# A change to a kernel

A Trainium2 kernel in raw Bass. Each change is traced through the code before it is run; then its result is given, and at the end why.

## The inputs

From the reference program:

~~~python
D_MODEL = 1024
BATCH = 1
SEQ = 256
DEPTH = 1
ATTN_HEADS = 8
HEAD_DIM = 64
ATTN_WIDTH = ATTN_HEADS * HEAD_DIM
Q_BLOCK = 128
POOL_WINDOWS = (2, 4, 8, 16)
POOL_GROUPS = len(POOL_WINDOWS)
POOL_WIDTH = D_MODEL - ATTN_WIDTH
POOL_GROUP_DIM = POOL_WIDTH // POOL_GROUPS
IN_WIDTH = 3 * ATTN_WIDTH + ATTN_HEADS + POOL_WIDTH
N_EXPERT_GROUPS = 4
EXPERTS_PER_GROUP = 8
TOP_K_EXPERT = 2
D_EXPERT = 256
N_MOD = 6
EPS = 1e-6
NEG_INF = -1e30
FGATE_BIAS_INIT = 3.0
CHUNK = 64
SB_HEADS = 8
SB_HEAD_DIM = 64
SB_WIDTH = SB_HEADS * SB_HEAD_DIM
HG_HEADS = 4
HG_HEAD_DIM = 128
HG_WIDTH = HG_HEADS * HG_HEAD_DIM
N_BRANCH = 2
D_FF = 4 * D_MODEL
IN_COLS = 3 * SB_WIDTH + 4 * HG_WIDTH + N_BRANCH * D_MODEL
_drawn_inputs = setup_inputs
def setup_inputs(seed=0):
    out = dict(first_inputs(seed))
    for name, value in second_inputs(seed + 1).items():
        if name != "x":
            out[name + "_2"] = value
    return out
def setup_inputs(seed=0):
    import zlib
    import numpy as np
    out = dict(_drawn_inputs(seed))
    spreads = {}
    factors = {'norm_mix_g': 6.121,
     'norm_ffn_g': 4.22,
     'b_fgate': 47.405,
     'b_router_group': 8.0,
     'b_router_expert': 8.0,
     'b_gate_2': 6.14,
     'lb_logits_2': 3.237,
     'hg_norm_g_2': 3.585}
    for name, (base, spread) in spreads.items():
        noise = np.random.default_rng([zlib.crc32(name.encode()), seed]).standard_normal(out[name].shape)
        drawn = base * np.exp(spread * noise) if base else spread * noise
        out[name] = __import__('jax').numpy.asarray(drawn.astype(out[name].dtype))
    for name, factor in factors.items():
        out[name] = (out[name] * factor).astype(out[name].dtype)
    return out
~~~

## The kernel

This version passes the check below. Parts that the changes do not touch are left out, as marked.

~~~python
import concourse.bass as bass
from concourse import mybir
from contextlib import ExitStack, contextmanager
import numpy as np
D = 1024
NE = 32
LIM = 32
# ... lines 8 to 18 stand in the diff
    t = {}
    t["ident"] = (p == f)
# ... lines 21 to 25 left out
    t["negst"] = np.where(p < f, 0.0, -1e30)
    t["st01"] = (p < f)
# ... lines 28 to 33 stand in the diff
        h = 1 << l
        m.append((p // (2 * h) == f // (2 * h)) & (p % (2 * h) < h) & (f % (2 * h) >= h))
    t["hgm"] = np.concatenate(m, 1)
    t["reset"] = np.broadcast_to((np.arange(256) % 64 != 0), (128, 256))
    return np.ascontiguousarray(np.concatenate([np.asarray(t[n], np.float32) for n, _ in CONSTS], 1))
# ... lines 39 to 56 left out
    def last(self):
        return self.sem, self.n
class Uncounted:
    def then_inc(self, sem, n):
        return self
# ... lines 62 to 75 left out
def flat(x):
    return x.rearrange("p a b -> p (a b)")
def build(nc, a, out):
# ... lines 79 to 81 left out
    with root:
        def tensors(ctx):
            return lambda name, shape, dt=fp: ctx.enter_context(nc.sbuf_tensor(name, shape, dt))
# ... lines 85 to 89 left out
        raw = [sb(f"raw{i}", [128, 2048]) for i in range(NR)]
        halves = ExitStack()
        whi = [tensors(halves)(f"whi{i}", [128, 2048], fr) for i in range(NS)]
        wlo = [tensors(halves)(f"wlo{i}", [128, 2048], fr) for i in range(NS)]
        halves.close()
        raw += [sb(f"raw{NR + i}", [128, 2048]) for i in range(2 * NS)]
        cst = sb("cst", [128, NCONST])
        C, o_ = {}, 0
# ... lines 98 to 100 left out
        X = sb("X", [128, 2, 1024])
        GT = sb("GT", [128, 2048])
        GTM, GTF = GT[:, 0:1024], GT[:, 1024:2048]
        both = ExitStack()
        XH = tensors(both)("XH", [128, 8, 256], fr)
        XL = tensors(both)("XL", [128, 8, 256], fr)
# ... lines 107 to 111 left out
        XT = sb("XT", [128, 8, 256])
        cc = sb("cc", [128, 8])
        ce = sb("ce", [128, 8])
        cact = sb("cact", [128, 8])
        gcol = sb("gcol", [128, 4, 8])
        badc = sb("badc", [128, 48])
        mcol = sb("mcol", [128, 5, 8])
        acol = sb("acol", [128, 2, 8])
# ... lines 120 to 126 left out
        p1 = ExitStack()
# ... lines 128 to 142 stand in the diff
        lf = t1("lf", [128, 2, 8])
        lt = t1("lt", [128, 2, 8])
# ... lines 145 to 147 left out
        SEL = t1("SEL", [16, 8], fr)
        one = t1("one", [128, 128], fr)
# ... lines 150 to 156 stand in the diff
        p2 = ExitStack()
        t2 = tensors(p2)
# ... lines 159 to 237 left out
        w_in, w_out = a["w_in_t"], a["w_out_t"]
        pieces = []
        def ada(b, k):
# ... lines 241 to 251 stand in the diff
            if y < NE // 4:
                pieces += [("exp", a["w_exp"], 4 * y + s, k) for k in range(2) for s in range(4)]
            if y:
                pieces += [("exp", a["w_exp"], 4 * y - 4 + s, 2) for s in range(4)]
        E1 = len(pieces)
# ... lines 257 to 270 left out
        split_no = {}
# ... lines 272 to 285 stand in the diff
            in_slot[k] = i
# ... lines 287 to 293 stand in the diff
        raw_landed = [sem(f"raw_landed{i}") for i in range(len(ring))]
        small = {n: sem(f"ld_{n}") for n in ("c", "first", "cst", "later", "badc", "g", "x", "wf", "bfg", "bands", "pw", "psc", "gtf",
# ... lines 296 to 300 left out
        def counter(name):
            steps.append(Steps(sem(name)))
# ... lines 303 to 309 stand in the diff
        x_pe, x_act, x_dve = counter("x_pe"), counter("x_act"), counter("x_dve")
# ... lines 311 to 313 left out
        def at(name):
            if counting[0]:
                return Steps.count.get(name, (hi_made.sem, 1))
            return Steps.count[name]
        def landed(i):
            return raw_landed[slot[i]], 16 * use[i]
        def loaded(name):
            return small[name], 16
        cur = {}
        bank_of, holder = {}, {}
        class Banks:
            def __init__(self, ids):
                self.ids, self.k = ids, 0
            def take(self, e, name):
                k = self.ids[self.k % len(self.ids)]
                self.k += 1
                if k in holder:
                    e.wait_ge(*at(("read", holder[k])))
                holder[k] = name
                bank_of[name] = k
                return ps[k]
        def bank(name):
            return ps[bank_of.get(name, 0)]
        def mm(e, o, l, r, start, stop):
            return e.matmul(o, l, r, start=start, stop=stop, skip_group_check=True)
        def mm3(e, o, l, r, start, stop):
            mm(e, o, l[0], r[0], start, False)
            mm(e, o, l[0], r[1], False, False)
            return mm(e, o, l[1], r[0], False, stop)
# ... lines 343 to 348 left out
        def sp_load(e, upto):
            while cur["sp"] < min(upto, NP):
# ... lines 351 to 353 left out
                r = ring[slot[i]]
# ... lines 355 to 361 stand in the diff
                    e.dma_start(r, w[b, k, :, :]).then_inc(raw_landed[slot[i]], 16)
        def sp_small(e, name, dst, src):
            e.dma_start(dst, src).then_inc(small[name], 16)
        def act_pieces(e, upto):
            while cur["act"] < upto:
# ... lines 367 to 370 left out
                if kind == "w":
                    j = split_no[i]
                    e.wait_ge(*landed(i))
                    if E1 <= i < E1 + NS:
# ... lines 375 to 394 stand in the diff
                cur["pool"] += 1
# ... lines 396 to 400 left out
        def dve_pieces(e, upto):
            while cur["dve"] < upto:
                i = cur["dve"]
                cur["dve"] += 1
                kind, w, b, k = pieces[i]
# ... lines 406 to 411 stand in the diff
            if b >= 10:
                d = GTF[:, 512 * (b % 2):512 * (b % 2) + 512]
                e.wait_ge(*loaded("gtf"))
                e.tensor_tensor(d, d, p[:, :], ALU.add).then_inc(*mix_dve(("read", ("ada", b)), ("mod", b)))
            else:
                d = mcol[:, b // 2, 4 * (b % 2):4 * (b % 2) + 4]
                e.wait_ge(*loaded("badc"))
                e.tensor_tensor(d, p[:, 0:4], badc[:, 4 * b:4 * b + 4], ALU.add).then_inc(
                    *mix_dve(("read", ("ada", b)), ("mod", b)))
        def pe_rows(e, banks, b, k):
            i = ai[(b, k)]
            p = banks.take(e, ("ada_rows", b)) if k == 0 else bank(("ada_rows", b))
            e.wait_ge(*at("crep"))
            e.wait_ge(*landed(i))
# ... lines 426 to 442 stand in the diff
            e.wait_ge(*steps_.last())
            e.activation(rs[:, t:t + 1], ss[:, t:t + 1], ACT.Ln, bias=C["eps"], scale=1.0 / D).then_inc(*steps_())
            e.wait_ge(*steps_.last())
# ... lines 446 to 448 left out
            e.tensor_scalar(dst[:, t, :], X[:, t, :], rs[:, t:t + 1], None, ALU.mult).then_inc(*steps_((name, "xn", t)))
        def pe_turn(e, banks, src, q, steps_, name):
            p = banks.take(e, (name, q))
            for c in (2 * q, 2 * q + 1):
                for t in range(2):
                    if c == 0 and name != "x0":
                        e.wait_ge(*at((name, "xn", t)))
                    i = turn(e, p[:, 256 * (c % 2) + 128 * t:256 * (c % 2) + 128 * t + 128], src[:, t, 128 * c:128 * c + 128])
            i.then_inc(*steps_((name, "turned", q)))
        def dve_columns(e, acols, bcols, steps_, name, parts=True):
# ... lines 459 to 472 left out
        def dve_low(e, q, steps_, name):
            sl = slice(2 * q, 2 * q + 2)
            e.wait_ge(*at((name, "H", q)))
            e.tensor_tensor(XL[:, sl, :], XT[:, sl, :], XH[:, sl, :], ALU.subtract).then_inc(*steps_((name, "ready", q)))
        def act_high(e, steps_, name, qs=range(4)):
            for q in qs:
# ... lines 479 to 509 stand in the diff
                for n in (2 * q, 2 * q + 1):
# ... lines 511 to 522 left out
        def token_major(e, banks, j, xname, steps_, name, between=None):
# ... lines 524 to 537 left out
        def act_copy(e, dst, scale, steps_, name):
            for q in range(2):
                e.wait_ge(*at((name, "mm", q)))
                e.activation(flat(dst[:, 2 * q:2 * q + 2, :]), bank((name, q))[:, :], ACT.Copy, scale=scale).then_inc(
                    *steps_(("read", (name, q)), (name, "out", q)))
# ... lines 543 to 545 left out
        def sp_mixer(e):
            sp_small(e, "c", cc[:, :], a["c_t"])
            sp_small(e, "x", X[:, :, :], a["x"][0].rearrange("(t p) d -> p t d", p=128))
# ... lines 549 to 567 stand in the diff
            e.activation(ce[:, :], cc[:, :], ACT.Exp, scale=-1.0).then_inc(*mix_act("ce"))
            for t in range(2):
# ... lines 570 to 609 stand in the diff
            act_heads(e, 0)
# ... lines 611 to 623 left out
            for g in range(2, 4):
# ... lines 625 to 630 stand in the diff
            e.wait_ge(*at(("mx", h)))
            if h >= 4:
                e.wait_ge(*at(("p_turned", h - 4)))
            for t, n, o in ((0, 128, 0), (1, 256, 128)):
                e.activation(Sp[h % 4][:, o:o + n], p[:, o:o + n], ACT.Exp, bias=mxs[:, h, t:t + 1], scale=-1.0,
                             accum_out=sms[:, h, t:t + 1]).then_inc(*mix_act(*[("soft", h), ("read", ("sc", h))] if t else []))
        def act_xt(e, qs):
# ... lines 638 to 644 stand in the diff
            e.wait_ge(*at(("band", g)))
            e.activation(dT[:, g, :], bank(("band", g))[:, 0:256], ACT.Copy).then_inc(*mix_act(("read", ("band", g)), ("dT", g)))
# ... lines 647 to 655 left out
        def dve_mixer(e):
# ... lines 657 to 662 left out
            e.tensor_tensor(cact[:, :], cc[:, :], ce[:, :], ALU.mult).then_inc(*mix_dve("cact"))
            e.wait_ge(*mix_dve.last())
            e.tensor_copy(crep[:, :, :], cact[:, :].rearrange("p (a b) -> p a b", b=1).broadcast_to([128, 8, 32])).then_inc(
                *mix_dve("crep"))
# ... lines 667 to 707 stand in the diff
            e.tensor_copy(FR[:, 128:384], p[0:16, 0:256]).then_inc(*mix_dve(("read", "frow"), "FR"))
# ... lines 709 to 711 left out
            dve_scale_probs(e, 0)
# ... lines 713 to 736 stand in the diff
            dve_ada(e, 7)
            dve_cat(e, 2)
            for g in range(2):
# ... lines 740 to 747 stand in the diff
            e.wait_ge(*mix_dve.last())
            e.scalar_tensor_tensor(out=AF, in0=mcol[:, 4, :], scalar=1.0, in1=gcol[:, 1, :], op0=ALU.add, op1=ALU.mult).then_inc(
# ... lines 750 to 756 left out
            for n in range(8):
                e.wait_ge(*at(("mix_sum", n)))
                e.wait_ge(*at(("x0", "T", n // 2)))
# ... lines 760 to 782 stand in the diff
            e.tensor_reduce(mxs[:, h, 0:1], p[:, 0:128], AX.X, ALU.min).then_inc(*mix_dve())
            e.tensor_reduce(mxs[:, h, 1:2], p[:, 128:384], AX.X, ALU.min).then_inc(*mix_dve(("mx", h)))
# ... lines 785 to 800 left out
        def dve_pooled(e, g):
# ... lines 802 to 805 left out
            e.wait_ge(*at(("catH", 4 + g)))
# ... lines 807 to 843 stand in the diff
                    mm(e, o, C["ones"], lf[:, 0, :], True, False)
# ... lines 845 to 879 stand in the diff
            pe_band(e, rest, 0)
# ... lines 881 to 895 left out
            pe_values(e, rest, 3)
# ... lines 897 to 911 stand in the diff
                    for c in range(4):
                        pe_logits(e, c)
                if n == 7:
# ... lines 915 to 930 stand in the diff
        def pe_scores(e, banks, n):
            p = [banks.take(e, ("sc", 2 * n + r)) for r in range(2)]
            if n == 0:
# ... lines 934 to 937 left out
                e.wait_ge(*at("SEL"))
# ... lines 939 to 944 stand in the diff
                    rows_ = slice(64 * r, 64 * r + 64)
# ... lines 946 to 977 left out
        def pe_mix_part(e, n, kb):
# ... lines 979 to 992 left out
        def pe_back(e, n):
            e.wait_ge(*at(("x1", n)))
            for t in range(2):
                k = 4 + 2 * t + n // 4
                if n % 4 == 0:
                    if k in holder:
                        e.wait_ge(*at(("read", holder[k])))
                    holder[k] = ("acc", t)
                i = mm(e, ps[k][:, 128 * (n % 4):128 * (n % 4) + 128], XT[:, n, 128 * t:128 * t + 128], C["ident"], n % 4 == 0, False)
            i.then_inc(*mix_pe(("back", n)))
# ... lines 1003 to 1014 left out
        xi = {(pieces[i][2], pieces[i][3]): i for i in range(E0, E1)}
# ... lines 1016 to 1022 stand in the diff
        def act_moe(e):
# ... lines 1024 to 1033 left out
            for t in range(2):
# ... lines 1035 to 1042 stand in the diff
            e.activation(r2[4][:, :], r2[4][:, :], ACT.Exp).then_inc(*moe_act("ev_exp"))
# ... lines 1044 to 1158 left out
            e.tensor_copy(CN[:, :], p[:, 64:96]).then_inc(*step(("read", "rank")))
# ... lines 1160 to 1203 left out
        def pe_moe(e, banks):
# ... lines 1205 to 1210 left out
            mm(e, p[:, 64:96], C["ones"], MK[:, 1, :], False, True).then_inc(*moe_pe("ranked"))
# ... lines 1212 to 1220 stand in the diff
                    p = pe_gate_up(e, ub.take(e, ("gu", y)), y, 0)
# ... lines 1222 to 1668 left out
            e.tensor_scalar(NON, C["ones"], -1.0, None, ALU.mult).then_inc(*hyb_dve("non"))
# ... lines 1670 to 2001 left out
def kernel(**inputs):
# ... lines 2003 to 2006 left out
    def chunked(w):
        return w.reshape(w.shape[0] // 128, 128, w.shape[1]).transpose(1, 0, 2)
# ... lines 2009 to 2014 left out
    w_in = x["w_in"][0]
# ... lines 2016 to 2019 left out
    data = {
# ... lines 2021 to 2026 left out
# ... lines 2027 to 2035 stand in the diff
        "w_router": chunked(_np.concatenate([x["w_router_group"][0],
# ... lines 2037 to 2061 left out
~~~

## The check

Each version is built for the chip and then run in the instruction-level simulator with its race detector on. The run must end, and the outputs must be finite and agree with the reference within bounds. A version can fail by a data race, a semaphore race, a deadlock, NaN or inf, wrong values, a read of memory that it has not written, or a refusal by the build. The simulator fills memory that was never written with NaN and refuses most reads of bytes that still belong to an earlier tile.

## Change 1, to the kernel above

~~~diff
--- before.py
+++ after.py
@@ -8,11 +8,11 @@
 MORE = 64
 NR = 5
 NS = 4
-CONSTS = [("ident", 128), ("o32", 128), ("eps", 1), ("su", 128), ("ones", 128), ("neg", 256), ("maskA", 8),
+CONSTS = [("ident", 128), ("o32", 128), ("eps", 1), ("su", 128), ("ones", 128), ("neg", 256), ("maskA", 8), ("sel8", 8),
           ("iota1", 64), ("desc", 8), ("ui", 128), ("negst", 128), ("hgm", 1024), ("reset", 256), ("st01", 128)]
 NCONST = sum(n for _, n in CONSTS)
 NFIRST = 257
-NSOON = NFIRST + 520
+NSOON = NFIRST + 528
 def const_table():
     p = np.arange(128)[:, None]
     f = np.arange(128)[None, :]
@@ -28,6 +28,7 @@
     t["iota1"] = np.broadcast_to(np.arange(1, 65), (128, 64))
     t["desc"] = np.broadcast_to(np.arange(8, 0, -1), (128, 8))
     t["maskA"] = (p % 8 == np.arange(8)[None, :]) & (p < 16)
+    t["sel8"] = (p % 32 == np.arange(8)[None, :])
     t["eps"] = np.full((128, 1), 1e-6)
     m = [p == f]
     for l in range(7):
@@ -128,15 +129,22 @@
         t1 = tensors(p1)
         xn = t1("xn", [128, 2, 1024])
         bfg = t1("bfg", [128, 8])
-        wf = t1("wf", [128, 8, 8])
+        wf = t1("wf", [128, 8, 32])
         psc = t1("psc", [128, 4])
         crep = t1("crep", [128, 8, 32])
+        sooner = [ExitStack() for _ in range(3)]
+        early = [tensors(sooner[0])("early0", [128, 2048])]
+        sooner[0].close()
         qT = t1("qT", [128, 4, 256])
         kT = t1("kT", [128, 4, 256])
         vt = t1("vt", [128, 2, 512])
         ut = xn[:, 1, :].rearrange("p (a b) -> p a b", a=2)
+        early.append(tensors(sooner[1])("early1", [128, 2048]))
+        sooner[1].close()
         bands = t1("bands", [128, 4, 384])
         pw = t1("pw", [128, 4, 128])
+        early.append(tensors(sooner[2])("early2", [128, 2048]))
+        sooner[2].close()
         dT = t1("dT", [128, 4, 256])
         Sp = [t1(f"Sp{i}", [128, 384]) for i in range(4)]
         pT = [t1(f"pT{i}", [128, 384]) for i in range(2)] + [xn[:, 0, 384 * i:384 * i + 384] for i in range(2)]
@@ -150,7 +158,7 @@
         late = t1("late", [128, 384], fr)
         mxs = t1("mxs", [128, 8, 2])
         sms = t1("sms", [128, 8, 2])
-        acc = [t1(f"acc{i}", [128, 512]) for i in range(2)] + [flat(XT[:, 2 * i:2 * i + 2, :]) for i in range(2)]
+        acc = [t1(f"acc{i}", [128, 512]) for i in range(2)]
         p1.close()
         WR, WS = [GTM[:, 288 * i:288 * i + 288].rearrange("p (a b) -> p a b", a=8) for i in range(2)]
         RB, RS = GTM[:, 576:612], GTM[:, 612:648]
@@ -241,11 +249,14 @@
             return "ada", a["w_ada"], b, k
         def dense(w, b, k):
             return "w", w, b, k
-        pieces += [ada(0, 0), ada(0, 1), ada(2, 0), dense(w_in, 0, 0), ada(2, 1), dense(w_in, 1, 0), dense(w_in, 2, 0)]
-        pieces += [ada(1, 0), ada(1, 1), ada(3, 0), dense(w_in, 0, 1), ada(3, 1), dense(w_in, 1, 1)]
-        pieces += [dense(w_in, 2, 1), ada(4, 0), dense(w_in, 3, 0), ada(4, 1), dense(w_in, 3, 1), ada(5, 0), ada(5, 1)]
+        def quarter(v, f):
+            return "quarter", a["w_ada_q"], v, f
+        pieces += [quarter(0, 0), quarter(1, 0)] + [dense(w_in, b, 0) for b in range(3)]
+        pieces += [quarter(v, f) for f in (1, 2) for v in range(2)] + [dense(w_in, 0, 1), quarter(0, 3), quarter(1, 3)]
+        pieces += [dense(w_in, 1, 1), dense(w_in, 2, 1), ada(4, 0), dense(w_in, 3, 0), ada(4, 1), dense(w_in, 3, 1), ada(5, 0), ada(5, 1)]
         pieces += [dense(w_out, 0, 1), ada(6, 0), dense(w_out, 1, 1), ada(6, 1), ada(7, 0), ada(7, 1), ada(8, 0), ada(8, 1)]
         pieces += [dense(w_out, 0, 0), ada(9, 0), dense(w_out, 1, 0), ada(9, 1)] + [ada(b, k) for b in (10, 11) for k in range(2)]
+        qi = {(pieces[i][2], pieces[i][3]): i for i in range(len(pieces)) if pieces[i][0] == "quarter"}
         ai = {(pieces[i][2], pieces[i][3]): i for i in range(len(pieces)) if pieces[i][0] == "ada"}
         E0 = len(pieces)
         for y in range(NE // 4 + 1):
@@ -272,14 +283,21 @@
         for i in range(NP):
             if pieces[i][0] == "w":
                 split_no[i] = len(split_no)
-        ring = [r[:, :] for r in raw]
-        turns = [(E0 + k) % NR for k in range(NR)] + [NR + k + NS * h for k in range(NS) for h in range(2)] + [13, 14]
+        ring = [r[:, :] for r in raw] + [GT[:, :]] + [x[:, :] for x in early] + [flat(X[:, :, :])]
+        fixed = {qi[(0, 1)]: 15, qi[(1, 1)]: 16, qi[(0, 2)]: 17, qi[(1, 2)]: 18}
         slot, use, earlier, in_slot, last_exp = [], [], [], {}, {}
+        taken = 0
         for i in range(NP):
-            k = i % NR
+            if i == E0:
+                turns = [(taken + k) % NR for k in range(NR)] + [19] + [NR + k + NS * h for k in range(NS) for h in range(2)] + [13, 14]
             if pieces[i][0] == "exp":
-                k = turns[(i - E0) % 15 if i < E1 - 6 else i - E1 + 13]
+                k = turns[(i - E0) % 16]
                 last_exp[k] = i
+            elif i in fixed:
+                k = fixed[i]
+            else:
+                k = (taken if i < E0 else i) % NR
+                taken += 1
             earlier.append(in_slot.get(k))
             use.append(1 + slot.count(k))
             slot.append(k)
@@ -287,7 +305,7 @@
         def low_on_pool(i):
             j = split_no[i]
             if i < E0:
-                return j >= 8
+                return False
             if i < E1 + 20:
                 return i in (E1, E1 + 1, E1 + 4)
             return j % 3 == 0
@@ -303,7 +321,7 @@
             return steps[-1]
         hi_made = counter("hi_made")
         lo_dve, lo_pool = counter("lo_dve"), counter("lo_pool")
-        ada_pe, ada_act = counter("ada_pe"), counter("ada_act")
+        ada_pe, ada_act, ada_dve = counter("ada_pe"), counter("ada_act"), counter("ada_dve")
         mix_pe, mix_act, mix_dve = counter("mix_pe"), counter("mix_act"), counter("mix_dve")
         moe_pe, moe_act, moe_dve = counter("moe_pe"), counter("moe_act"), counter("moe_dve")
         rt_dve = counter("rt_dve")
@@ -355,7 +373,9 @@
                 if earlier[i] is not None:
                     e.wait_ge(*at(("freed", earlier[i])))
                 if kind == "exp":
-                    if slot[i] >= NR:
+                    if slot[i] == 19:
+                        e.wait_ge(*at(("x0", "turned", 3)))
+                    elif slot[i] >= NR:
                         e.wait_ge(*at(("wread", 8 + (slot[i] - NR) % NS if slot[i] < NR + 2 * NS else 11)))
                     e.dma_start(r, w[b, :, 2048 * k:2048 * k + 2048]).then_inc(raw_landed[slot[i]], 16)
                 else:
@@ -375,20 +395,28 @@
                         e.wait_ge(*at(("freed", last_exp[NR + j % NS])))
                     elif j >= NS:
                         e.wait_ge(*at(("wread", j - NS)))
-                    e.activation(whi[j % NS][:, :], r, ACT.Copy).then_inc(*hi_made(("hi", j)))
+                    for x in ([slice(0, 1024), slice(1024, 2048)] if j < 3 else [slice(0, 2048)]):
+                        e.activation(whi[j % NS][:, x], r[:, x], ACT.Copy).then_inc(*hi_made(("hi", j), ("hi", j, x.start // 1024)))
+        def act_quarter(e, f):
+            for v in range(2):
+                e.wait_ge(*at(("quarter", v, f)))
+                if f >= 2:
+                    e.wait_ge(*at(("quarter_read", f - 2)))
+                e.activation(acc[v][:, 256 * (f % 2):256 * (f % 2) + 256], bank(("quarter", v, f))[:, 0:256], ACT.Copy).then_inc(
+                    *ada_act(("read", ("quarter", v, f)), ("quarter_out", v, f)))
         def act_ada(e, b):
-            s = acc[b // 2 % 2 if b < 4 else b % 2 + 2 * (b >= 10)]
             e.wait_ge(*at(("ada_rows", b)))
-            if b not in (0, 2):
-                e.wait_ge(*at(("accread", b - 1 if b < 4 else (1, 3)[b % 2] if b < 6 else b - 2)))
-            e.activation(s[:, :], bank(("ada_rows", b))[:, :], ACT.Copy).then_inc(*ada_act(("read", ("ada_rows", b)), ("acc", b)))
+            e.wait_ge(*at(("accread", b - 2)))
+            e.activation(acc[b % 2][:, :], bank(("ada_rows", b))[:, :], ACT.Copy).then_inc(
+                *ada_act(("read", ("ada_rows", b)), ("acc", b)))
         def low_part(e, i, steps_):
             j = split_no[i]
-            e.wait_ge(*at(("hi", j)))
             if E1 <= i < E1 + NS:
                 e.wait_ge(*at(("freed", last_exp[NR + NS + j % NS])))
-            e.tensor_tensor(wlo[j % NS][:, :], ring[slot[i]], whi[j % NS][:, :], ALU.subtract).then_inc(
-                *steps_(("lo", j), ("freed", i)))
+            for x in ([slice(0, 1024), slice(1024, 2048)] if i < E0 else [slice(0, 2048)]):
+                e.wait_ge(*at(("hi", j, x.start // 1024) if j < 3 else ("hi", j)))
+                e.tensor_tensor(wlo[j % NS][:, x], ring[slot[i]][:, x], whi[j % NS][:, x], ALU.subtract).then_inc(
+                    *steps_(("lo", j, x.start // 1024), *[("lo", j), ("freed", i)] if x.stop == 2048 else []))
         def pool_pieces(e, upto):
             while cur["pool"] < upto:
                 i = cur["pool"]
@@ -406,6 +434,39 @@
                 r = ring[slot[i]]
                 if kind == "w" and not low_on_pool(i):
                     low_part(e, i, lo_dve)
+        def dve_products(e, b, k):
+            s, i = acc[b % 2], ai[(b, k)]
+            r = ring[slot[i]]
+            if k == 0:
+                e.wait_ge(*at(("quarter_read", 3)))
+            e.wait_ge(*landed(i))
+            for c in range(4):
+                x, m = r[:, 512 * c:512 * c + 512], cact[:, 4 * k + c:4 * k + c + 1]
+                if k + c == 0:
+                    x = e.tensor_scalar(s[:, :], x, m, None, ALU.mult)
+                else:
+                    e.wait_ge(*ada_dve.last())
+                    x = e.scalar_tensor_tensor(out=s[:, :], in0=x, scalar=m, in1=s[:, :], op0=ALU.mult, op1=ALU.add)
+                x.then_inc(*ada_dve(*[("freed", i)] if c == 3 else [], *[("acc", b)] if c == 3 and k else []))
+        def dve_quarter(e, f):
+            e.wait_ge(*at(("quarter_sum", f)))
+            e.wait_ge(*loaded("badc"))
+            e.tensor_tensor(mcol[:, 0:2, 2 * f:2 * f + 2], bank(("quarter_sum", f))[:, 0:4].rearrange("p (v c) -> p v c", v=2),
+                            badc[:, 0:16].rearrange("p (v c) -> p v c", v=2)[:, :, 2 * f:2 * f + 2], ALU.add).then_inc(
+                *mix_dve(("read", ("quarter_sum", f))))
+            s = slice(2 * f, 2 * f + 2)
+            e.wait_ge(*mix_dve.last())
+            e.wait_ge(*loaded("g"))
+            e.scalar_tensor_tensor(out=acol[:, 0, s], in0=mcol[:, 1, s], scalar=1.0, in1=gcol[:, 0, s],
+                                   op0=ALU.add, op1=ALU.mult).then_inc(*mix_dve())
+            e.wait_ge(*mix_dve.last())
+            if f == 0:
+                e.wait_ge(*at(("n1", "turned", 0)))
+            for c in (2 * f, 2 * f + 1):
+                src = XT[:, c, :] if f else bank(("n1", 0))[:, 256 * c:256 * c + 256]
+                e.tensor_scalar(XT[:, c, :], src, acol[:, 0, c:c + 1], mcol[:, 0, c:c + 1], ALU.mult, ALU.add).then_inc(
+                    *mix_dve(*[("n1", "T", f)] if c % 2 else [], *[("read", ("n1", 0))] if c == 1 else []))
+            dve_low(e, f, mix_dve, "n1")
         def dve_ada(e, b):
             p = bank(("ada", b))
             e.wait_ge(*at(("ada_sum", b)))
@@ -426,17 +487,36 @@
             for c in range(4):
                 x = mm(e, p[32 * c:32 * c + 32, :], crep[:, 4 * k + c, :], ring[slot[i]][:, 512 * c:512 * c + 512], k == 0, k == 1)
             x.then_inc(*ada_pe(("freed", i), *[("ada_rows", b)] if k else []))
+        def pe_quarter(e, banks, f):
+            for v in range(2):
+                i = qi[(v, f)]
+                p = banks.take(e, ("quarter", v, f))
+                e.wait_ge(*at("crep"))
+                e.wait_ge(*landed(i))
+                for c in range(8):
+                    x = mm(e, p[32 * (c % 4):32 * (c % 4) + 32, 0:256], crep[:, c, :], ring[slot[i]][:, 256 * c:256 * c + 256],
+                           c < 4, c >= 4)
+                x.then_inc(*ada_pe(("freed", i), ("quarter", v, f)))
+        def pe_quarter_sum(e, banks, f):
+            p = banks.take(e, ("quarter_sum", f))
+            e.wait_ge(*loaded("first"))
+            for v in range(2):
+                e.wait_ge(*at(("quarter_out", v, f)))
+                for q in range(2):
+                    o = 256 * (f % 2) + 128 * q
+                    x = mm(e, p[:, 2 * v + q:2 * v + q + 1], acc[v][:, o:o + 128], C["o32"][:, 0:1], v + q == 0, v + q == 2)
+            x.then_inc(*mix_pe(("quarter_sum", f), ("quarter_read", f)))
         def pe_ada(e, banks, b):
-            s = acc[b // 2 % 2 if b < 4 else b % 2 + 2 * (b >= 10)]
+            s, one_ = acc[b % 2], C["ones" if b < 6 else "o32"]
             p = banks.take(e, ("ada", b))
             e.wait_ge(*at(("acc", b)))
-            e.wait_ge(*loaded("first"))
+            e.wait_ge(*loaded("cst"))
             if b >= 10:
-                mm(e, p[:, :], C["o32"], s[:, :], True, True).then_inc(*mix_pe(("ada_sum", b), ("accread", b)))
+                mm(e, p[:, :], one_, s[:, :], True, True).then_inc(*mix_pe(("ada_sum", b), ("accread", b)))
             else:
                 for q in range(3):
-                    mm(e, p[:, q:q + 1], s[:, 128 * q:128 * q + 128], C["o32"][:, 0:1], q == 0, False)
-                mm(e, p[:, 3:4], s[:, 384:512], C["o32"][:, 0:1], False, True).then_inc(*mix_pe(("ada_sum", b), ("accread", b)))
+                    mm(e, p[:, q:q + 1], s[:, 128 * q:128 * q + 128], one_[:, 0:1], q == 0, False)
+                mm(e, p[:, 3:4], s[:, 384:512], one_[:, 0:1], False, True).then_inc(*mix_pe(("ada_sum", b), ("accread", b)))
         def act_stat(e, t, ready, steps_, name):
             e.wait_ge(*ready)
             e.activation(flat(XT[:, 4 * t:4 * t + 4, :]), X[:, t, :], ACT.Square, accum_out=ss[:, t:t + 1]).then_inc(*steps_())
@@ -479,31 +559,29 @@
                 sl = slice(2 * q, 2 * q + 2)
                 e.wait_ge(*at((name, "T", q)))
                 e.activation(XH[:, sl, :], XT[:, sl, :], ACT.Copy).then_inc(*steps_((name, "H", q)))
-        def feature_half(e, banks, j, half, name):
+        def feature_part(e, banks, j, cs, name):
             h, l = whi[j % NS], wlo[j % NS]
             for q in range(2):
-                p = bank((name, q)) if half else banks.take(e, (name, q))
+                p = bank((name, q)) if cs[0] else banks.take(e, (name, q))
                 for n in (2 * q, 2 * q + 1):
-                    for c in range(4):
+                    for c in cs:
                         if n == 0:
-                            e.wait_ge(*at(("n1", "ready", 2 * half + c // 2)))
-                            e.wait_ge(*at(("lo", j)))
-                        w = slice(512 * c + 128 * n, 512 * c + 128 * n + 128)
-                        i = mm3(e, p[:, 256 * (n % 2):256 * (n % 2) + 256], (h[:, w], l[:, w]),
-                                (XH[:, 4 * half + c, :], XL[:, 4 * half + c, :]), half == 0 and n % 2 == 0 and c == 0,
-                                half == 1 and c == 3)
-                i.then_inc(*mix_pe(*[(name, "mm", q)] if half else [], *[("wread", j)] if q else []))
-        def token_half(e, banks, j, half, name, t):
+                            e.wait_ge(*at(("n1", "ready", c // 2)))
+                            e.wait_ge(*at(("lo", j, c % 4 // 2)))
+                        w = slice(512 * (c % 4) + 128 * n, 512 * (c % 4) + 128 * n + 128)
+                        i = mm3(e, p[:, 256 * (n % 2):256 * (n % 2) + 256], (h[:, w], l[:, w]), (XH[:, c, :], XL[:, c, :]),
+                                c == 0 and n % 2 == 0, c == 7)
+                i.then_inc(*mix_pe(*[(name, "mm", q)] if c == 7 else [], *[("wread", j)] if q and c % 4 == 3 else []))
+        def token_part(e, banks, j, cs, name, t):
             h, l = whi[j % NS], wlo[j % NS]
-            p = bank((name, t)) if half else banks.take(e, (name, t))
+            p = bank((name, t)) if cs[0] else banks.take(e, (name, t))
             x = slice(128 * t, 128 * t + 128)
-            e.wait_ge(*at(("lo", j)))
-            for c in range(4):
-                e.wait_ge(*at(("n1", "ready", 2 * half + c // 2)))
-                w = slice(512 * c, 512 * c + 512)
-                i = mm3(e, p[:, :], (XH[:, 4 * half + c, x], XL[:, 4 * half + c, x]), (h[:, w], l[:, w]),
-                        half == 0 and c == 0, half == 1 and c == 3)
-            i.then_inc(*mix_pe(*[(name, "mm", t)] if half else [], *[("wread", j)] if t else []))
+            for c in cs:
+                e.wait_ge(*at(("n1", "ready", c // 2)))
+                e.wait_ge(*at(("lo", j, c % 4 // 2)))
+                w = slice(512 * (c % 4), 512 * (c % 4) + 512)
+                i = mm3(e, p[:, :], (XH[:, c, x], XL[:, c, x]), (h[:, w], l[:, w]), c == 0, c == 7)
+            i.then_inc(*mix_pe(*[(name, "mm", t)] if c == 7 else [], *[("wread", j)] if t and c % 4 == 3 else []))
         def feature_major(e, banks, j, xname, steps_, name, between=None):
             for q in range(2):
                 p = banks.take(e, (name, q))
@@ -549,19 +627,22 @@
             sp_small(e, "first", cst[:, 0:NFIRST], a["consts"][:, 0:NFIRST])
             sp_small(e, "badc", badc[:, :], a["b_ada_cols"])
             sp_small(e, "g", gcol[:, :, :], a["g_cols"])
-            sp_load(e, 7)
+            sp_load(e, 5)
             sp_small(e, "wf", wf[:, :, :], a["w_f"])
             sp_small(e, "bfg", bfg[:, :], a["b_fgate"][0:1, :].broadcast_to([128, 8]))
             sp_small(e, "cst", cst[:, NFIRST:NSOON], a["consts"][:, NFIRST:NSOON])
-            sp_load(e, 18)
+            sp_load(e, 16)
+            e.wait_ge(*at(("freed", qi[(0, 2)])))
             sp_small(e, "bands", bands[:, :, :].rearrange("p a b -> p (a b)"), a["bands"])
             sp_small(e, "pw", pw[:, :, :], a["w_pool_t"])
             sp_small(e, "psc", psc[:, :], a["pool_scale_cols"])
+            sp_load(e, 24)
             sp_small(e, "later", cst[:, NSOON:], a["consts"][:, NSOON:])
+            e.wait_ge(*at(("freed", qi[(0, 1)])))
             sp_small(e, "wr", WR, a["w_router"])
             sp_small(e, "rb", RB, a["b_router"][0:1, :].broadcast_to([128, 36]))
             sp_small(e, "gtf", GTF, a["b_ada"][0:1, 5120:6144].broadcast_to([128, 1024]))
-            sp_load(e, E0 + NR)
+            sp_load(e, E0 + 6)
         def act_mixer(e):
             e.preload_act_table_set("natural_log_exp_and_others")
             e.wait_ge(*loaded("c"))
@@ -570,40 +651,44 @@
                 if t == 0:
                     e.wait_ge(*loaded("first"))
                 act_stat(e, t, loaded("x"), mix_act, "n1")
-            act_ada(e, 0)
-            act_pieces(e, 4)
-            act_ada(e, 2)
-            act_high(e, mix_act, "n1", (0, 1))
-            act_pieces(e, 7)
-            act_ada(e, 1)
-            act_pieces(e, 11)
-            act_ada(e, 3)
-            act_high(e, mix_act, "n1", (2, 3))
+            act_quarter(e, 0)
+            act_pieces(e, 3)
+            act_high(e, mix_act, "n1", (0,))
+            act_pieces(e, 5)
+            act_quarter(e, 1)
+            act_high(e, mix_act, "n1", (1,))
+            act_quarter(e, 2)
+            act_pieces(e, 10)
+            act_high(e, mix_act, "n1", (2,))
+            act_quarter(e, 3)
+            act_pieces(e, 13)
+            act_high(e, mix_act, "n1", (3,))
+            act_pieces(e, 14)
+            e.wait_ge(*at("flog_parts"))
+            e.activation(dT[:, 0, :], bank("flog_parts")[:, 0:256], ACT.Copy).then_inc(*mix_act(("read", "flog_parts"), "flog_out"))
+            act_copy(e, qT, -0.125, mix_act, "q")
             act_pieces(e, 16)
-            act_copy(e, qT, -0.125, mix_act, "q")
             e.wait_ge(*at("lt"))
             e.activation(lf[:, :, :], lt[:, :, :], ACT.Abs).then_inc(*mix_act())
             e.wait_ge(*mix_act.last())
             e.activation(lf[:, :, :], lf[:, :, :], ACT.Exp, scale=-1.0).then_inc(*mix_act())
             e.wait_ge(*mix_act.last())
             e.activation(lf[:, :, :], lf[:, :, :], ACT.Ln, bias=1.0).then_inc(*mix_act("lf_log"))
+            act_copy(e, kT, 1.0, mix_act, "k")
             act_pieces(e, 18)
-            act_copy(e, kT, 1.0, mix_act, "k")
-            act_ada(e, 4)
-            act_pieces(e, 21)
             act_rows(e, vt, 0, mix_act, "v")
-            act_ada(e, 5)
             act_soft(e, 0)
             act_soft(e, 1)
             act_rows(e, vt, 1, mix_act, "v")
+            act_pieces(e, 21)
             act_soft(e, 2)
             act_soft(e, 3)
-            act_pieces(e, 23)
             act_ada(e, 6)
             act_rows(e, ut, 0, mix_act, "u")
             act_soft(e, 4)
             act_soft(e, 5)
             act_xt(e, (0, 1))
+            act_pieces(e, 23)
             act_ada(e, 7)
             act_xt(e, (2, 3))
             act_rows(e, ut, 1, mix_act, "u")
@@ -625,6 +710,8 @@
                 act_pooled(e, g)
             act_pieces(e, 31)
             act_heads(e, 3)
+            act_ada(e, 10)
+            act_ada(e, 11)
             act_pieces(e, E0)
         def act_soft(e, h):
             p = bank(("sc", h))
@@ -638,7 +725,8 @@
             for q in qs:
                 e.wait_ge(*at(("x0", "turned", q)))
                 if q == 0:
-                    e.wait_ge(*at("flog_sum"))
+                    e.wait_ge(*at("flog_parts"))
+                    e.wait_ge(*at(("n1", "ready", 3)))
                 e.activation(flat(XT[:, 2 * q:2 * q + 2, :]), bank(("x0", q))[:, :], ACT.Copy).then_inc(
                     *mix_act(("read", ("x0", q)), ("x0", "T", q)))
         def act_band(e, g):
@@ -667,41 +755,39 @@
             e.wait_ge(*loaded("x"))
             for t in range(2):
                 dve_scale(e, t, xn, mix_dve, "n1")
-            for q in (2, 3):
+            dve_quarter(e, 0)
+            dve_pieces(e, 3)
+            for q in range(1, 4):
                 e.wait_ge(*at(("n1", "turned", q)))
                 e.tensor_copy(flat(XT[:, 2 * q:2 * q + 2, :]), bank(("n1", q))[:, :]).then_inc(*mix_dve(("read", ("n1", q))))
-            dve_ada(e, 0)
-            dve_pieces(e, 4)
-            dve_ada(e, 2)
-            dve_half(e, 0)
-            dve_pieces(e, 7)
-            e.wait_ge(*loaded("first"))
+            dve_pieces(e, 5)
             e.tensor_copy(one[:, :], C["ident"]).then_inc(*mix_dve())
+            dve_quarter(e, 1)
             e.wait_ge(*loaded("cst"))
             e.tensor_scalar(late[:, 0:128], C["neg"][:, 128:256], -1.0, None, ALU.mult).then_inc(*mix_dve())
             e.tensor_scalar(late[:, 128:384], C["neg"], -1.0, None, ALU.mult).then_inc(*mix_dve("late"))
-            dve_ada(e, 1)
-            dve_pieces(e, 11)
-            dve_ada(e, 3)
-            dve_half(e, 1)
+            e.tensor_copy(SEL[:, :], C["maskA"][0:16, :]).then_inc(*mix_dve("SEL"))
+            dve_quarter(e, 2)
+            dve_pieces(e, 10)
+            dve_quarter(e, 3)
             dve_pieces(e, 14)
+            dve_products(e, 4, 0)
             p = bank("flog")
             e.wait_ge(*at("flog_sum"))
             e.wait_ge(*loaded("bfg"))
             e.tensor_tensor(lt[:, :, :], p[:, 0:16].rearrange("p (a b) -> p a b", a=2), row2(bfg[:, :]), ALU.add).then_inc(
                 *mix_dve(("read", "flog"), "lt"))
-            e.wait_ge(*at(("n1", "H", 3)))
-            e.tensor_copy(SEL[:, :], C["maskA"][0:16, :]).then_inc(*mix_dve("SEL"))
+            dve_pieces(e, 16)
             e.wait_ge(*at("lf_log"))
             e.scalar_tensor_tensor(out=lf[:, :, :], in0=lt[:, :, :], scalar=0.0, in1=lf[:, :, :],
                                    op0=ALU.min, op1=ALU.subtract).then_inc(*mix_dve("lf"))
-            dve_pieces(e, 17)
             pf = bank("cum")[:, 0:16].rearrange("p (a b) -> p a b", a=2)
             e.wait_ge(*at("cum_sum"))
             e.tensor_copy(Fh[:, :, :], pf).then_inc(*mix_dve())
             e.wait_ge(*mix_dve.last())
             e.tensor_copy(FF[:, :, 0:8], Fh[:, :, :]).then_inc(*mix_dve())
             e.tensor_tensor(FF[:, :, 8:16], pf, Fh[:, :, :], ALU.subtract).then_inc(*mix_dve(("read", "cum"), "FF"))
+            dve_products(e, 4, 1)
             p = bank("frow")
             e.wait_ge(*at("f_turned"))
             e.tensor_copy(FR[:, 0:128], p[0:16, 0:128]).then_inc(*mix_dve())
@@ -713,24 +799,28 @@
             dve_scale_probs(e, 1)
             dve_scores(e, 2)
             dve_scores(e, 3)
-            dve_ada(e, 4)
+            dve_products(e, 5, 0)
             dve_probs(e, 0)
             dve_probs(e, 1)
             dve_scale_probs(e, 2)
             dve_scale_probs(e, 3)
+            dve_products(e, 5, 1)
+            dve_pieces(e, 21)
             dve_scores(e, 4)
             dve_scores(e, 5)
-            dve_ada(e, 5)
+            dve_ada(e, 4)
             dve_probs(e, 2)
             dve_probs(e, 3)
             dve_scale_probs(e, 4)
             dve_scale_probs(e, 5)
+            dve_pieces(e, 23)
             dve_scores(e, 6)
             dve_scores(e, 7)
             dve_cat(e, 0)
             dve_scale_probs(e, 6)
             dve_scale_probs(e, 7)
             dve_cat(e, 1)
+            dve_ada(e, 5)
             dve_ada(e, 6)
             dve_probs(e, 4)
             dve_probs(e, 5)
@@ -740,8 +830,10 @@
                 dve_pooled(e, g)
             dve_probs(e, 6)
             dve_probs(e, 7)
+            dve_pieces(e, 29)
             for g in range(2, 4):
                 dve_pooled(e, g)
+            dve_pieces(e, 31)
             dve_cat(e, 3)
             dve_ada(e, 8)
             dve_ada(e, 9)
@@ -760,23 +852,6 @@
                 e.scalar_tensor_tensor(out=XT[:, n, :], in0=ps[n % 4][:, 256 * (n // 4):256 * (n // 4) + 256],
                                        scalar=mcol[:, 2, n:n + 1], in1=XT[:, n, :], op0=ALU.mult, op1=ALU.add).then_inc(
                     *mix_dve(("x1", n), ("read", ("x1", n))))
-        def dve_half(e, half):
-            s = slice(4 * half, 4 * half + 4)
-            e.wait_ge(*at(("mod", half)))
-            e.wait_ge(*at(("mod", 2 + half)))
-            e.wait_ge(*loaded("g"))
-            e.scalar_tensor_tensor(out=acol[:, 0, s], in0=mcol[:, 1, s], scalar=1.0, in1=gcol[:, 0, s],
-                                   op0=ALU.add, op1=ALU.mult).then_inc(*mix_dve())
-            e.wait_ge(*mix_dve.last())
-            for q in (2 * half, 2 * half + 1):
-                if not half:
-                    e.wait_ge(*at(("n1", "turned", q)))
-                for c in (2 * q, 2 * q + 1):
-                    src = XT[:, c, :] if half else bank(("n1", q))[:, 256 * (c % 2):256 * (c % 2) + 256]
-                    e.tensor_scalar(XT[:, c, :], src, acol[:, 0, c:c + 1], mcol[:, 0, c:c + 1], ALU.mult, ALU.add).then_inc(
-                        *mix_dve(*[("n1", "T", q)] if c % 2 else [], *[("read", ("n1", q))] if c % 2 and not half else []))
-            for q in (2 * half, 2 * half + 1):
-                dve_low(e, q, mix_dve, "n1")
         def dve_scores(e, h):
             p = bank(("sc", h))
             e.wait_ge(*at(("scored", h // 2)))
@@ -807,37 +882,44 @@
             e.tensor_tensor(XL[:, 4 + g, :], dT[:, g, :], XH[:, 4 + g, :], ALU.subtract).then_inc(*mix_dve(("cat", 4 + g)))
         def pe_mixer(e):
             qb, kb, vb, ab = Banks([0, 1]), Banks([2, 3]), Banks([4, 5]), Banks([6, 7])
-            pe_rows(e, ab, 0, 0)
+            pe_quarter(e, ab, 0)
             e.wait_ge(*loaded("first"))
-            for q in range(4):
-                pe_turn(e, vb if q < 2 else kb, xn, q, mix_pe, "n1")
-            pe_rows(e, ab, 0, 1)
-            pe_rows(e, ab, 2, 0)
-            pe_ada(e, qb, 0)
-            pe_rows(e, ab, 2, 1)
-            pe_ada(e, qb, 2)
-            feature_half(e, qb, 0, 0, "q")
-            feature_half(e, kb, 1, 0, "k")
-            pe_rows(e, ab, 1, 0)
-            pe_rows(e, ab, 1, 1)
-            token_half(e, vb, 2, 0, "v", 0)
-            pe_rows(e, ab, 3, 0)
-            pe_ada(e, ab, 1)
-            pe_rows(e, ab, 3, 1)
-            token_half(e, vb, 2, 0, "v", 1)
-            pe_ada(e, ab, 3)
-            feature_half(e, qb, 3, 1, "q")
+            pe_turn(e, vb, xn, 0, mix_pe, "n1")
+            pe_quarter_sum(e, ab, 0)
+            pe_turn(e, vb, xn, 1, mix_pe, "n1")
+            for q in (2, 3):
+                pe_turn(e, kb, xn, q, mix_pe, "n1")
+            feature_part(e, qb, 0, (0, 1), "q")
+            feature_part(e, kb, 1, (0, 1), "k")
+            pe_quarter(e, ab, 1)
+            token_part(e, vb, 2, (0, 1), "v", 0)
+            pe_quarter_sum(e, ab, 1)
+            token_part(e, vb, 2, (0, 1), "v", 1)
+            pe_quarter(e, ab, 2)
+            feature_part(e, qb, 0, (2, 3), "q")
+            pe_quarter_sum(e, ab, 2)
+            feature_part(e, kb, 1, (2, 3), "k")
+            pe_quarter(e, ab, 3)
+            token_part(e, vb, 2, (2, 3), "v", 0)
+            pe_quarter_sum(e, ab, 3)
+            token_part(e, vb, 2, (2, 3), "v", 1)
+            feature_part(e, qb, 3, (4, 5), "q")
+            feature_part(e, qb, 3, (6, 7), "q")
+            p = ab.take(e, "flog_parts")
+            e.wait_ge(*loaded("wf"))
+            for c in range(8):
+                i = mm(e, p[32 * (c % 4):32 * (c % 4) + 32, 0:256], wf[:, c, :], XT[:, c, :], c < 4, c >= 4)
+            i.then_inc(*mix_pe("flog_parts"))
+            feature_part(e, kb, 4, (4, 5, 6, 7), "k")
             p = ab.take(e, "flog")
-            e.wait_ge(*loaded("wf"))
-            for t in range(2):
-                for c in range(8):
-                    i = mm(e, p[:, 8 * t:8 * t + 8], XT[:, c, 128 * t:128 * t + 128], wf[:, c, :], c == 0, c == 7)
+            e.wait_ge(*at("flog_out"))
+            e.wait_ge(*loaded("cst"))
+            for t in range(2):
+                i = mm(e, p[:, 8 * t:8 * t + 8], dT[:, 0, 128 * t:128 * t + 128], C["sel8"], t == 0, t == 1)
             i.then_inc(*mix_pe("flog_sum"))
-            feature_half(e, kb, 4, 1, "k")
-            pe_block(e, ab, 4)
+            token_part(e, vb, 5, (4, 5, 6, 7), "v", 0)
             p = ab.take(e, "cum")
             e.wait_ge(*at("lf"))
-            e.wait_ge(*loaded("cst"))
             for t in range(2):
                 o = p[:, 8 * t:8 * t + 8]
                 if t:
@@ -845,35 +927,33 @@
                 mm(e, o, C["su"], lf[:, t, :], not t, False)
                 i = mm(e, o, C["ident"], lf[:, t, :], False, True)
             i.then_inc(*mix_pe("cum_sum"))
-            token_half(e, vb, 5, 1, "v", 0)
+            token_part(e, vb, 5, (4, 5, 6, 7), "v", 1)
             p = ab.take(e, "frow")
             e.wait_ge(*at("FF"))
             for t in range(2):
                 i = turn(e, p[0:16, 128 * t:128 * t + 128], FF[:, t, :])
             i.then_inc(*mix_pe("f_turned"))
-            pe_block(e, ab, 5)
+            token_part(e, ab, 6, (0, 1, 2, 3), "u", 0)
             pe_scores(e, qb, 0)
-            token_half(e, vb, 5, 1, "v", 1)
             pe_scores(e, kb, 1)
-            pe_ada(e, ab, 4)
-            token_half(e, ab, 6, 0, "u", 0)
+            token_part(e, ab, 7, (4, 5, 6, 7), "u", 0)
             pe_probs(e, vb, 0)
             pe_probs(e, vb, 1)
+            pe_scores(e, qb, 2)
             pe_block(e, vb, 6)
-            token_half(e, ab, 7, 1, "u", 0)
-            pe_scores(e, qb, 2)
-            pe_ada(e, vb, 5)
+            token_part(e, ab, 6, (0, 1, 2, 3), "u", 1)
+            pe_ada(e, vb, 4)
             pe_turn(e, vb, X, 0, mix_pe, "x0")
             pe_turn(e, vb, X, 1, mix_pe, "x0")
-            token_half(e, ab, 6, 0, "u", 1)
             pe_probs(e, vb, 2)
             pe_probs(e, vb, 3)
             pe_block(e, vb, 7)
             pe_turn(e, vb, X, 2, mix_pe, "x0")
             pe_turn(e, vb, X, 3, mix_pe, "x0")
-            token_half(e, ab, 7, 1, "u", 1)
+            token_part(e, ab, 7, (4, 5, 6, 7), "u", 1)
             pe_scores(e, kb, 3)
             rest = Banks([4, 5, 6, 7])
+            pe_ada(e, rest, 5)
             pe_values(e, rest, 0)
             pe_values(e, rest, 1)
             pe_ada(e, rest, 6)
@@ -897,15 +977,17 @@
             pe_ada(e, rest, 8)
             for n in range(4):
                 pe_mix_part(e, n, 1)
+            pe_block(e, rest, 10)
             pe_ada(e, rest, 9)
-            for n in range(4, 8):
-                pe_mix_part(e, n, 1)
             p = rest.take(e, "shift")
             e.wait_ge(*at(("mod", 7)))
             e.wait_ge(*loaded("wr"))
             for c in range(8):
                 i = mm(e, p[:, 0:36], BF[:, c:c + 1].broadcast_to([128, 128]), WR[:, c, :], c == 0, c == 7)
             i.then_inc(*mix_pe("shifted"))
+            for n in range(4, 8):
+                pe_mix_part(e, n, 1)
+            pe_block(e, rest, 11)
             for n in range(8):
                 pe_mix_part(e, n, 0)
                 if n == 6:
@@ -915,16 +997,15 @@
                     pe_logits(e, 4)
                 if n >= 2:
                     pe_back(e, n - 2)
+            pe_back(e, 6)
             pe_logits(e, 5)
+            pe_back(e, 7)
             pe_logits(e, 6)
-            pe_back(e, 6)
-            pe_back(e, 7)
             pe_logits(e, 7)
             for k in range(1, 4):
                 holder[k] = ("x1", 4 + k)
-            few = Banks([1, 2])
             for b in (10, 11):
-                pe_block(e, few, b)
+                pe_ada(e, Banks([b - 9]), b)
         def pe_block(e, banks, b):
             for k in range(2):
                 pe_rows(e, banks, b, k)
@@ -939,6 +1020,7 @@
                 e.wait_ge(*at("FR"))
             for r in range(2):
                 mm(e, p[r][:, 0:384], one[:, :], late[:, :], True, False)
+            for r in range(2):
                 mm(e, p[r][:, 0:384], SEL[:, 2 * n + r:2 * n + r + 1].broadcast_to([16, 128]), FR[:, :], False, False)
             for t, n_, o in ((0, 128, 0), (1, 256, 128)):
                 for r in range(2):
@@ -1016,7 +1098,7 @@
         def sp_moe(e):
             for n in X1:
                 e.wait_ge(*at(n))
-            sp_load(e, E0 + 15)
+            sp_load(e, E0 + 16)
             e.wait_ge(*at("mask"))
             sp_small(e, "fin", GTM, a["norm_final_g"].rearrange("(a n) -> a n", a=1).broadcast_to([128, 1024]))
             sp_load(e, E1 + NR)
@@ -1035,8 +1117,6 @@
                 for h in range(2):
                     e.activation(XNH[:, t, 512 * h:512 * h + 512], ps[4 + 2 * t + h][:, :], ACT.Copy, scale=rs[:, t:t + 1]).then_inc(
                         *moe_act(("xnh", 2 * t + h)))
-            act_ada(e, 10)
-            act_ada(e, 11)
             e.wait_ge(*at("lg_less"))
             e.activation(r4[1][:, :, :], r4[1][:, :, :], ACT.Exp).then_inc(*moe_act("lg_exp"))
             e.wait_ge(*at("ev_diff"))
@@ -1212,9 +1292,6 @@
             gb, ub, db, tb = Banks([0, 2]), Banks([1]), Banks([2, 0]), Banks([3])
             for q in range(4):
                 pe_gather(e, gb, 0, q)
-                if q == 1:
-                    pe_ada(e, Banks([3]), 10)
-                    pe_ada(e, Banks([1]), 11)
             gb = db
             for y in range(NQ + 1):
                 if y < NQ:
@@ -2027,9 +2104,10 @@
         "b_ada_cols": cols(x["b_ada"][0]),
         "b_ada": x["b_ada"],
         "b_fgate": x["b_fgate"],
-        "w_f": chunked(w_in[:, 1536:1544]),
+        "w_f": chunked(_np.pad(w_in[:, 1536:1544], ((0, 0), (0, 24)))),
         "pool_scale_cols": cols(x["pool_scale"][0]),
         "w_pool_t": x["w_pool"][0].transpose(1, 0, 2),
+        "w_ada_q": x["w_ada"][0][:, 0:2048].reshape(8, 128, 2, 4, 256).transpose(2, 3, 1, 0, 4).reshape(2, 4, 128, 2048),
         "w_ada": blocked(x["w_ada"][0]),
         "w_in_t": blocked(_np.concatenate([w_in[:, 0:1536], w_in[:, 1544:2056]], 1)),
         "w_out_t": blocked(x["w_out"][0]),
~~~

### Trace

1. Hunks in order.
- CONSTS, NSOON: `sel8` (8 columns) added; "cst" part 520 to 528.
- p1 tensors: `wf` 8 to 32 columns; three `early` tensors over qT/kT, bands/pw and dT/Sp; `acc` loses its two XT views.
- Pieces: ada 0..3 become eight `quarter` pieces.
- Ring: 15 = GT, 16..18 = early, 19 = X; expert turns become 16 long; no Pool low parts before E0.
- `ada_dve` counter; the slot 19 wait; split hi/lo steps.
- New `act_quarter`, `dve_products`, `dve_quarter`, `pe_quarter`, `pe_quarter_sum`; `act_ada` and `pe_ada` use `acc[b % 2]`; feature/token parts by chunk list.
- Reordered streams of SP, ACT, DVE and PE; flog through dT; ada 10 and 11 moved from moe to mixer; `w_f` padded, `w_ada_q` added.

2. Constants: su 128 + ones 128 + neg 256 + maskA 8 + sel8 8 = 528, matching NSOON. `wf` gains 768 B per partition and the table 32 B. The total cannot be formed, since many tensor lines are left out.

3. Piece indices. 0,1 quarters f=0; 2,3,4 w (j0..2); 5..8 quarters f=1,2; 9 w j3; 10,11 quarters f=3; 12,13 w; 14 ada(4,0); 15 w j6; 16 ada(4,1); 17 w j7; 18,19 ada 5; 20 w j8; 21 ada(6,0); 22 w j9; 23 ada(6,1); 24,25 ada 7; up to 35. So E0 = 36. Pieces 5..8 go to slots 15..18; the others rotate over 0..4, giving 9 slot 0, 16 slot 2, 21 slot 2, 23 slot 4, 35 slot 1. There are 96 experts, six full turns of 16, so `(i - E0) % 16` needs no tail case.

4. Do the overlays collide? early0 is 2048 columns, qT plus kT; early1 is bands 1536 plus pw 512; early2 is dT plus 1024 columns of Sp. qT's writer waits `("q","mm",q)`, issued on PE after quarter 1's matmuls, and the Trainium skill's TensorE page says matmuls complete in program order. Bands wait for `("freed", qi[(0, 2)])`, WR and GTF for `("freed", qi[(0, 1)])`. dT's writer waits `flog_parts`, after quarter 2 on PE. These orders hold.

5. Quarter arithmetic. Four 32-row strips, `c < 4` starting and `c >= 4` adding, fill all 128 rows; `o32[:,0:1]` then sums them as the old path did. In `pe_quarter_sum` only the first column starts; the others find cleared bits and overwrite, which the PSUM page allows. For b = 4, 5 the partial sums are distinct on each partition, so `C["ones"]` is the right vector, and `pe_ada` now waits "cst", which carries it. `w_ada_q` transposes to (v, f, 128, 8, 256), agreeing with `256 * c`.

6. flog. Row 32(c%4)+head holds a partial sum and `sel8` is `p % 32 == head`, so dT.T @ sel8 sums the four. The padded rows are zero and all 128 rows are written. XT is complete, since PE has waited for ready 3. The values agree.

7. Early streams. ab takes 6,7 for quarter 0, 6 for its sum, then 7,6 for quarter 1 with the second waiting on `dve_quarter(0)`. DVE's `dve_low(0)` needs H0, which ACT gives after `act_pieces(3)`. Quarter 2 needs `dve_quarter(1)`, whose inputs precede it on PE. whi[0] for j4 waits wread 0, given by the q part (2,3). No cycle is met up to the scores. The low part of j7 (piece 17) must come before `token_part(e, ab, 7, ...)` finishes; no printed DVE call covers it before `dve_pieces(e, 21)`, but the old printed calls lack it too, so it belongs to old lines 709 to 711, left out. That place is left undecided.

8. Middle of the mixer: is acc handed over in a consistent order? `act_ada` waits `("accread", b - 2)`: act_ada(6) waits accread 4 and act_ada(7) waits accread 5. Only `pe_ada` gives accread. New PE order: `pe_block(e, vb, 6)`, u1, `pe_ada(e, vb, 4)`, x0 turns 0 and 1, probs 2 and 3, `pe_block(e, vb, 7)`, x0 turns 2 and 3, u1 second half, `pe_scores(e, kb, 3)`, `rest = ...`, `pe_ada(e, rest, 5)`. So accread 5 now comes after x0 turn 3.

9. Which bank does x0 turn 3 take? vb alternates 4, 5: n1 q0 → 4, n1 q1 → 5, v0 → 4, v1 → 5, then probs 0 and 1, block 6, ada 4, x0 0, x0 1, probs 2 and 3, block 7, x0 2, x0 3. The body of `pe_probs` is left out, but the calls come in pairs, so if each takes the same number n of banks, 2n keeps the parity. Block 6 → 4, ada 4 → 5, x0 0 → 4, x0 1 → 5, block 7 → 4, x0 2 → 5, x0 3 → 4. Block 7 takes one bank: `banks.take(e, ("ada_rows", b)) if k == 0`. Thus holder[4] is ("ada_rows", 7) when x0 turn 3 takes it, and `take` emits `e.wait_ge(*at(("read", holder[k])))`.

10. Who meets that wait? `("read", ("ada_rows", 7))` is incremented only by the activation in `act_ada(e, 7)`, behind `e.wait_ge(*at(("accread", 5)))`. accread 5 is incremented by the last matmul of `pe_ada(e, rest, 5)`, on the same PE stream, behind x0 turn 3. The cycle is PE turn 3 → ACT act_ada(7) → PE pe_ada(5) → PE turn 3. In the old order `pe_ada(e, vb, 5)` stood before the x0 turns, so accread 5 was already given. Is there another increment? `ada_dve` names only freed and ("acc", b). None is printed.

11. Can the streams reach it? `act_ada(6)` needs accread 4, given before the x0 turns; `act_xt(0, 1)` needs x0 0 and 1 and ready 3; probs 2 needs bank 4 released by that act_xt. Block 7 needs landed 24 and 25: slot 0 freed by `dve_products(5, 1)`, slot 1 by j8's low part in `dve_pieces(e, 21)`. PE therefore arrives at x0 turn 3, unless something earlier stops it, and ACT arrives at act_ada(7). Both stop on every schedule.

12. Remaining places. Slot 19 waits `("x0", "turned", 3)`, itself behind the cycle, and then SP holds too. The removed `loaded("first")` before the `one` copy is covered, since `dve_quarter(0)` precedes it on DVE and PE waited for "first" before quarter_sum 0. For `act_xt`, ready 3 covers DVE's reads of XT and flog_parts the PE's. `("hi", j)` is named on both halves for j < 3; the body of Steps is left out.

13. Weighing: values and overlays close where printed. The certain fault is the cycle of steps 8 to 10, with bank 4 held by ada_rows 7 while accread 5 moved behind the turn that needs that bank. The forecast is a hang in the mixer.

Verdict before the run: it deadlocks (chance of passing: 5 in 100).

### Result

The version deadlocked.

~~~text
DeadlockException: Deadlock detected!
simulate(): machine quiescent with 29 timeline(s) still parked — deadlock:
  core 0 I-123: parked on SemWait { wait: SyncWait { sync_type: semaphore, id: 151, ant_name: Some("ada_pe"), wait_mode: sem_ge_imm, wait_value: Some(13), wait_reg: None }, receive_overhead_ns: 0 }
  core 0 I-1247: parked on SemWait { wait: SyncWait { sync_type: semaphore, id: 154, ant_name: Some("mix_pe"), wait_mode: sem_ge_imm, wait_value: Some(50), wait_reg: None }, receive_overhead_ns: 8 }
  core 0 I-2683: parked on SemWait { wait: SyncWait { sync_type: semaphore, id: 152, ant_name: Some("ada_act"), wait_mode: sem_ge_imm, wait_value: Some(10), wait_reg: None }, receive_overhead_ns: 29 }
[cut]
~~~

## Trying a fix

Steps 8 to 11 found it. The `ada_act` 10 wait is x0 turn 3 needing `act_ada(e, 7)`, after eight quarter copies and ada 6. The `mix_pe` 50 wait is likely accread 5. The `ada_pe` 13 wait is likely SP needing piece (8, 0).

~~~diff
--- before.py
+++ after.py
@@ -814,4 +814,5 @@
             dve_scale_probs(e, 4)
             dve_scale_probs(e, 5)
+            dve_ada(e, 5)
             dve_pieces(e, 23)
             dve_scores(e, 6)
@@ -821,5 +822,4 @@
             dve_scale_probs(e, 7)
             dve_cat(e, 1)
-            dve_ada(e, 5)
             dve_ada(e, 6)
             dve_probs(e, 4)
@@ -948,4 +948,5 @@
             pe_probs(e, vb, 2)
             pe_probs(e, vb, 3)
+            pe_ada(e, ab, 5)
             pe_block(e, vb, 7)
             pe_turn(e, vb, X, 2, mix_pe, "x0")
@@ -954,5 +955,4 @@
             pe_scores(e, kb, 3)
             rest = Banks([4, 5, 6, 7])
-            pe_ada(e, rest, 5)
             pe_values(e, rest, 0)
             pe_values(e, rest, 1)
~~~

accread 5 now precedes block 7. `ab` gives bank 6, whose u0 copy precedes `act_xt(e, (0, 1))` on ACT, so the vb rotation is unchanged. The earlier `dve_ada(e, 5)` empties bank 6 before `rest` reaches `pe_ada(e, rest, 6)`, and its inputs need no later DVE step. No storage is added. The risk is a fault hidden behind the hang: acc reused by ada 10 and 11 near later tensors, slot 19, or left-out lines. Chance of passing: 72 in 100.

The patched version passed the check.

The pass confirms that the hang is gone; the patched version was not run on a chip. The patch cures the fault: accread 5 no longer stands behind turn 3. It gives up placing `pe_ada` 5 after `pe_scores(e, kb, 3)` and `dve_ada(e, 5)` after `dve_cat(e, 1)`, and the rest of the change stays. That `rest` reaches bank 6 at ada 6 rests on the left-out body of `pe_values`. The `dve_ada(e, 5)` hunk was not tested alone, so its need is not proven.

## Why change 1 failed

The rule is from the code: each stream runs its waits in order, and `take` makes PE wait for the last reader of the bank. Before the change `pe_ada(e, vb, 5)` stood ahead of the x0 turns, so accread 5 was given before PE could stop at them. A chip would hang too (not run): the Trainium skill's page on debugging hangs names an unsatisfiable set of semaphore waits.

The trace in hindsight. Steps 8 to 11 decided it and reached the reported cycle. Step 12 is likely false where it ties SP's stop to slot 19, "and then SP holds too": the `ada_pe` 13 wait fits the `freed` of piece 26, ada(8, 0), needed by piece 31 in slot 2, before any expert load. SP is still behind the same cycle. Step 7 left j7's low part open on left-out lines; the patched version passed, so that doubt is settled. Step 9's bank numbers rested on the unseen body of `pe_probs`, but the fault does not: with two banks in `vb`, turn 3 gets block 7's bank at either parity. Step 3's "96 experts" is a slip for 96 expert pieces, since `NE` is 32; the six turns of 16 stand. No second fault showed.

To carry over. When a producer such as `pe_ada` is moved later on an engine's stream, check every wait that it now stands behind on that stream: none may be for a step that itself waits, directly or through other streams, for the moved instruction. The waits that `take` emits count too, so recount the rotating PSUM banks.
